# A change to a kernel

A Trainium2 kernel in raw Bass. Each change is traced through the code before it is run; then its result is given, and at the end why.

## The inputs

From the reference program:

~~~python
D_MODEL = 1024
BATCH = 1
SEQ = 1024
DEPTH = 1
CTX_LEN = 256
GRID_W = 64
D_MIX = D_MODEL
D_CONV = D_MIX // 2
D_RWKV = D_MIX - D_CONV
RWKV_HEAD = 64
RWKV_HEADS = D_RWKV // RWKV_HEAD
W_LORA = 64
A_LORA = 64
G_LORA = 128
N_DIR = 2
D_FF = ((8 * D_MODEL // 3 + 127) // 128) * 128
PROJ = 3 * D_CONV + 3 * D_RWKV + W_LORA + A_LORA + G_LORA
RMS_EPS = 1e-6
GN_EPS = 64e-5
DECAY_SCALE = math.exp(-0.5)
HEAD_DIM = 64
FOX_HEADS = 8
SB_HEADS = 4
POOL_GROUPS = 4
POOL_WINDOWS = (2, 4, 8, 16)
POOL_GROUP_DIM = 64
FOX_W = FOX_HEADS * HEAD_DIM
SB_W = SB_HEADS * HEAD_DIM
POOL_W = POOL_GROUPS * POOL_GROUP_DIM
D_MIX_2 = FOX_W + POOL_W + SB_W
Q_BLOCK = 128
EPS = 1e-6
NEG = -1e30
IN_SPLITS = (
    FOX_W, FOX_W, FOX_W, FOX_W,
    FOX_HEADS,
    POOL_W, POOL_W,
    SB_W, SB_W, SB_W, SB_W,
)
D_IN = sum(IN_SPLITS)
_drawn_inputs = setup_inputs
def setup_inputs(seed=0):
    out = dict(first_inputs(seed))
    for name, value in second_inputs(seed + 1).items():
        if name != "x":
            out[name + "_2"] = value
    return out
def setup_inputs(seed=0):
    import zlib
    import numpy as np
    out = dict(_drawn_inputs(seed))
    spreads = {}
    factors = {'ctx': 8.0,
     'c_ctx': 8.0,
     'ada_b': 3.484,
     'rw_w0': 2.736,
     'rw_w_up': 7.157,
     'rw_k_k': 8.0,
     'rw_k_a': 7.414,
     'rw_ln_g': 4.995,
     'rw_ln_b': 8.0,
     'ffn_conv_b': 8.0,
     'norm_g_2': 5.069,
     'q_norm_g_2': 8.0,
     'k_norm_g_2': 8.0,
     'pool_scale_2': 8.0}
    for name, (base, spread) in spreads.items():
        noise = np.random.default_rng([zlib.crc32(name.encode()), seed]).standard_normal(out[name].shape)
        drawn = base * np.exp(spread * noise) if base else spread * noise
        out[name] = __import__('jax').numpy.asarray(drawn.astype(out[name].dtype))
    for name, factor in factors.items():
        out[name] = (out[name] * factor).astype(out[name].dtype)
    return out
~~~

## The kernel

This version passes the check below. Parts that the changes do not touch are left out, as marked.

~~~python
import numpy as np
import concourse.bass as bass
import concourse.mybir as mybir
from contextlib import ExitStack
F32 = mybir.dt.float32
F32R = mybir.dt.float32r
BF16 = mybir.dt.bfloat16
ALU = mybir.AluOpType
ACT = mybir.ActivationFunctionType
P = 128
D = 1024
KD = D // P
SEQ, CTX = 1024, 256
TOK = CTX + SEQ
# ... lines 15 to 17 left out
NFF = 22
# ... lines 19 to 26 left out
BANK = 512
# ... lines 28 to 71 left out
def projections(nc, d, t):
    NADA = 16 * P
    GADA = KD
    ROOT_SHIFT = 10
    SLOTS_ADA = 3
# ... lines 77 to 111 left out
    before = {name: old for name, old, _ in TILES}
# ... lines 113 to 120 left out
    with ExitStack() as st:
        sem = Sems(nc, st, "b_")
        sb = lambda n, s, dt=F32: st.enter_context(nc.sbuf_tensor("b_" + n, s, dt))
        raw = t["raw_in"]
        with nc.sbuf_tensor("b_ada_in", [P, SLOTS_ADA, NADA], F32) as ada_in:
# ... lines 126 to 130 left out
        gain = sb("gain", [P, 2, KD])
# ... lines 132 to 147 left out
        ps = [st.enter_context(nc.psum_tensor(f"b_ps{n}", [P, BANK], F32)) for n in range(8)]
# ... lines 149 to 269 left out
        def _(pe):
# ... lines 271 to 292 left out
            def first_dense(names, g):
# ... lines 294 to 298 left out
                for k in K_ORDER:
                    pe.wait_ge(sem("h_lo"), KD * g + k + 1)
                    for x in names:
                        w_hi, w_lo = weights(slot[(x, 0)])
# ... lines 303 to 513 left out
                act.wait_ge(sem("gain"), 1)
# ... lines 515 to 806 left out
                a.then_inc(sem("gain"), 1)
                dve.wait_ge(sem("gain"), 1)
# ... lines 809 to 907 left out
def scan(nc, d, t):
# ... lines 909 to 916 left out
    with ExitStack() as st:
        sem = Sems(nc, st, "c_")
        sb = lambda n, s, dt=F32: st.enter_context(nc.sbuf_tensor("c_" + n, s, dt))
# ... lines 920 to 992 left out
                done = sem(f"w1_raw{n}") if n < 3 else t["ahead"](f"w1_{n}")
# ... lines 994 to 1278 left out
        def _(dve):
# ... lines 1280 to 1312 left out
            def dot(out, left, right_t, negate):
                rows, cols, js = left.shape[1], *right_t.shape[1:]
                prod = mul[:, 0:rows * cols * js].rearrange("p (i k j) -> p i k j", i=rows, k=cols)
# ... lines 1316 to 1331 left out
            def blocks(T, part):
# ... lines 1333 to 1364 left out
                if part == 2:
                    dot(turned(w[:, low]), n12, t22[:, low], False)
                    dve.sem_inc(sem("w_last"), 1)
                    dot(u12[:, low], u11[:, low, low], w[:, :, low], True)
                if part == 3:
                    dot(u12[:, top], u11[:, top], w, True)
                    dve.sem_inc(sem("ui"), 1)
# ... lines 1372 to 1397 left out
        def _(pool):
# ... lines 1399 to 1402 left out
            for k in range(KD // 2):
# ... lines 1404 to 1406 left out
                nc.gpsimd.tensor_tensor(hc[:, k, 1], hc[:, k, 1].bitcast(F32), hc[:, k, 0].bitcast(F32), ALU.subtract).then_inc(sem("hc_lo"), 1)
            for n in range(3):
# ... lines 1409 to 1411 left out
                nc.gpsimd.tensor_tensor(w1_lo[:, n], w1_raw[:, n % 2], w1_hi[:, n].bitcast(F32), ALU.subtract).then_inc(sem("w1_lo"), 1)
def mix_up(nc, d, t):
    G = range(2)
    CONV = KD // 2
    PLAIN = 2
# ... lines 1417 to 1422 stand in the diff
        hc, h2, x1, y = t["hc"], t["h2"], t["x"], t["y"]
        hi, lo = t["h2_hi"], t["h2_lo"]
        w1_raw, w1_hi, w1_lo = t["w1_raw"], t["w1_hi"], t["w1_lo"]
        w2_raw, w2_hi, w2_lo = t["w2_raw"], t["w2_hi"], t["w2_lo"]
        with ExitStack() as early:
            at_first = lambda n, s: early.enter_context(nc.sbuf_tensor("e_" + n, s, F32))[:]
            at_first("y_place", [P, PAIRS, SEQ])
            at_first("w1_place", [P, 8, CONV, P])
            sq, rstd = at_first("sq", [P, 2, SEQ]), at_first("rstd", [P, 2, SEQ])
            g_up, sg = at_first("g_up", [P, CH]), at_first("sg", [P, SEQ])
        raw = sb("raw_up", [P, 2, KD, P])
        main_hi, main_lo = sb("main_hi", [P, 4, CONV, P], F32R), sb("main_lo", [P, 4, CONV, P], F32R)
        with ExitStack() as norming:
            squared, total = (norming.enter_context(nc.sbuf_tensor("e_" + n, [P, 2, BANK], F32))[:] for n in ("squared", "total"))
        late_hi, late_lo = sb("late_hi", [P, 2, CONV, P], F32R), sb("late_lo", [P, 2, CONV, P], F32R)
# ... lines 1438 to 1440 left out
        with nc.sbuf_tensor("e_whole0", [P, KD, BANK], F32) as whole0:
            whole = [whole0[:], t["whole1"]]
        t_lo_of = sb("t_lo0", [P, KD, BANK], F32R)[:], t["t_lo1"]
        gain = sb("gain", [P, KD])
        means, vars_, gates = (st.enter_context(nc.psum_tensor("e_" + n, [P, 2 * BANK], F32)) for n in ("means", "vars", "gates"))
# ... lines 1446 to 1448 left out
        NB = len(banks)
        acc = vars_[:].rearrange("p (h w) -> p h w", w=GRID_W)
        A11, S1, S2, S3, A12, S4, A22 = range(7)
        w_hi = {A11: main_hi[:, 0], S1: main_hi[:, 1], A12: main_hi[:, 2], A22: main_hi[:, 3], S3: late_hi[:, 0], S4: late_hi[:, 1], S2: t["s2_hi"]}
        w_lo = {A11: main_lo[:, 0], S1: main_lo[:, 1], A12: main_lo[:, 2], A22: main_lo[:, 3], S3: late_lo[:, 0], S4: late_lo[:, 1], S2: t["s2_lo"]}
        a_of = {A11: raw[:, 0, 0:CONV], A12: raw[:, 0, CONV:KD], S1: raw[:, 1, 0:CONV], A22: raw[:, 1, CONV:KD]}
        a21 = a_of[S1]
        sums_w = t["sums_w"]
        source = {**{n: a_of[n] for n in (A11, A12, A22)}, S1: sums_w[:, 0], S2: sums_w[:, 1], S3: sums_w[:, 2], S4: sums_w[:, 3]}
        FIRST = (A11, A12, S1, A22)
# ... lines 1459 to 1467 left out
        PRODUCTS = [(A11, b_of(top, 0)), (S1, (t_hi[T1], t_lo[T1])), (S2, (t_hi[T2], t_lo[T2])), (S3, (t_hi[T3], t_lo[T3])),
                    (A12, b_of(low, 0)), (S4, b_of(low, 1)), (A22, (t_hi[T4], t_lo[T4]))]
        READ_BY = ("p1c", "u4", "u2", "c22", "c11", "c12", "c21")
        P1, P5, P6, P7, P2, P3, P4 = range(7)
        made_by = {slot: n + 1 for n, (slot, _) in enumerate(PRODUCTS)}
        base = lambda i: 4 * PLAIN + 7 * (i - PLAIN)
        bank_of = lambda i, n: banks[(7 * (i - PLAIN) + n) % NB]
# ... lines 1475 to 1480 stand in the diff
        as_rows = lambda ap: ap.rearrange("p (h w) -> p h w", w=GRID_W)
        shift = t["mod"][:, 0, 24:32]
        bonus = [hi_lo.bitcast(F32) for hi_lo in (h2[:, CONV + j, 1] for j in range(PAIRS))]
        block = st.enter_context(nc.Block())
        @block.sync
        def _(sp):
# ... lines 1487 to 1518 left out
            def load_up(i):
                sp.wait_ge(sem(f"w_lo{A22}"), i)
                sp.dma_start(raw[:], d["w_ffn"][i]).then_inc(sem("raw"), 16)
            def store(i):
                sp.wait_ge(sem("z"), i + 1)
                sp.dma_start(d["zs"][i], z[:]).then_inc(sem("stored") if i < NFF - 2 else t["ahead"]("z_stored"), 16)
            load_up(1)
            for i in range(1, NFF):
                if i + 1 < NFF:
                    load_up(i + 1)
                else:
                    sp.wait_ge(sem(f"w_lo{S4}"), made(S4, NFF - 1))
                    sp.wait_ge(sem("prod"), base(NFF - 1) + made_by[S2])
                    for s in range(2):
                        sp.dma_start(t["raw_down"][:, s], d["w_down"][s][:, 0:NFF // 2]).then_inc(t["ahead"](f"down{s}"), 16)
                    sp.wait_ge(sem(f"w_lo{A22}"), made(A22, NFF - 1))
                    sp.wait_ge(sem("stored"), 16 * 4)
                    for m in range(2):
                        sp.dma_start(t["z_ahead"][m], d["zs"][2 * m:2 * m + 2, :, cols(0)].rearrange("n p c -> p n c")).then_inc(t["ahead"](f"z{m}"), 16)
                store(i - 1)
            sp.wait_ge(sem("stored"), 16 * (NFF - 2))
        @block.tensor
        def _(pe):
# ... lines 1542 to 1619 left out
            for n, (s, g) in enumerate(UP_FIRST):
                for slot in ((A11, A12), (S1, A22))[s]:
                    pe.wait_ge(sem(f"w_lo{slot}"), 1)
# ... lines 1623 to 1631 left out
                mm.then_inc(sem("prod"), 1)
            def plain_turn(i):
                for s in range(2):
                    for g in G:
# ... lines 1636 to 1639 left out
                        for slot in ((A11, A12), (S1, A22))[s]:
                            pe.wait_ge(sem(f"w_lo{slot}"), made(slot, i))
# ... lines 1642 to 1646 left out
                        mm.then_inc(sem("prod"), 1)
# ... lines 1648 to 1657 left out
            def product_of(i, n):
                slot, (x_hi, x_lo) = PRODUCTS[n]
                pe.wait_ge(sem(f"w_lo{slot}"), made(slot, i))
# ... lines 1661 to 1666 left out
                mm.then_inc(sem("prod"), 1)
# ... lines 1668 to 1672 left out
        def _(act):
            A = nc.scalar.activation
            def w1_high(n):
                act.wait_ge(t["ahead"](f"w1_{n}") if n < 5 else sem(f"w1_raw{n}"), 16)
                act.wait_ge(sem("part"), 2 * (n - 3) + 2)
                A(w1_hi[:, n % 3], w1_raw[:, n % 2], ACT.Copy).then_inc(sem("w1_hi"), 1)
            def w2_high(n):
                act.wait_ge(sem(f"w2_raw{n % 2}"), 16 * (n // 2 + 1))
                A(w2_hi[:, n], w2_raw[:, n % 2], ACT.Copy).then_inc(sem("w2_hi"), 1)
# ... lines 1682 to 1697 left out
            def mix_high(j):
                act.wait_ge(sem("gated"), j + 1)
                A(hi[:, CONV + j], y[:, j], ACT.Copy).then_inc(sem("mix_hi"), 1)
# ... lines 1701 to 1712 left out
            def normed_high(g, k):
# ... lines 1714 to 1716 left out
                A(hi[:, k, cols(g)], whole[g][:, k], ACT.Copy).then_inc(sem("n_hi"), 1)
            def t_high(n):
# ... lines 1719 to 1721 left out
                A(t_hi[n], t_whole[n], ACT.Copy).then_inc(sem(f"t_hi{n}"), 1)
# ... lines 1723 to 1750 left out
            def up_high(slot, i):
# ... lines 1752 to 1755 left out
                else:
                    act.wait_ge(sem("sum_w"), 4 * (i - PLAIN) + (S1, S2, S3, S4).index(slot) + 1)
                if i == PLAIN and slot in (S3, S4):
                    act.wait_ge(sem("pre"), 2 * KD)
                if 1 <= i <= PLAIN and slot in FIRST:
                    at = {A11: 3, A12: 3, S1: 4, A22: 4}[slot] if i == 1 else 4 + {A11: 2, A12: 2, S1: 4, A22: 4}[slot]
                    act.wait_ge(sem("prod"), at)
                elif i > PLAIN:
                    act.wait_ge(sem("prod"), base(i - 1) + made_by[slot])
                A(w_hi[slot], a_of[slot] if i < PLAIN else source[slot], ACT.Copy).then_inc(sem(f"w_hi{slot}"), 1)
            def grid_first(i, g):
                act.wait_ge(sem("prod"), (1 + 2 * g, 4 + 1 + g)[i])
                if i:
                    act.wait_ge(sem("conv"), 8)
                A(rows_of(g), as_rows(first_ps[i][g]), ACT.Copy).then_inc(sem("grid_first"), 1)
            def val_first(i, g):
                act.wait_ge(sem("prod"), (2 + 2 * g, 4 + 3 + g)[i])
                A(val[g][i], first_ps[i][2 + g], ACT.Copy).then_inc(sem("val_first"), 1)
# ... lines 1774 to 1783 left out
            def first_kept(i):
                act.wait_ge(sem("prod"), base(i) + 1)
                if i > PLAIN:
                    act.wait_ge(sem("c11"), turn(i) - 1)
                A(p1c, bank_of(i, P1), ACT.Copy).then_inc(sem("p1c"), 1)
# ... lines 1789 to 1820 left out
            for slot in (A11, A12):
# ... lines 1822 to 1832 left out
            for slot in (A11, S2, S3):
                up_high(slot, PLAIN)
            first_tap(1)
            for g in G:
# ... lines 1837 to 1847 stand in the diff
                for slot in (S4, A22) if i + 1 < NFF else ():
                    up_high(slot, i + 1)
        @block.gpsimd
        def _(pool):
            TT = nc.gpsimd.tensor_tensor
            def w1_low(n):
                pool.wait_ge(sem("w1_hi"), n - 2)
                TT(w1_lo[:, n % 3], w1_raw[:, n % 2], w1_hi[:, n % 3].bitcast(F32), ALU.subtract).then_inc(sem("w1_lo"), 1)
            def w2_low(n):
                pool.wait_ge(sem("w2_hi"), n + 1)
                TT(w2_lo[:, n], w2_raw[:, n % 2], w2_hi[:, n].bitcast(F32), ALU.subtract).then_inc(sem("w2_lo"), 1)
            def mix_low(j):
                pool.wait_ge(sem("mix_hi"), j + 1)
                TT(lo[:, CONV + j], y[:, j], hi[:, CONV + j].bitcast(F32), ALU.subtract).then_inc(sem("mix_lo"), 1)
            def normed_low(g, k):
                pool.wait_ge(sem("n_hi"), KD * g + k + 1)
                TT(lo[:, k, cols(g)], whole[g][:, k], hi[:, k, cols(g)].bitcast(F32), ALU.subtract).then_inc(sem("n_lo1"), 1)
            def up_low(slot, i):
                pool.wait_ge(sem(f"w_hi{slot}"), made(slot, i))
                TT(w_lo[slot], a_of[slot] if i < PLAIN else source[slot], w_hi[slot].bitcast(F32), ALU.subtract).then_inc(sem(f"w_lo{slot}"), 1)
            def sum_w(slot, i):
# ... lines 1869 to 1872 left out
                if slot == S2:
                    pool.wait_ge(sem("sum_w"), at + 1)
                    TT(sums_w[:, 1], sums_w[:, 0], a_of[A11], ALU.subtract).then_inc(sem("sum_w"), 1)
                if slot == S3:
                    TT(sums_w[:, 2], a_of[A11], a21, ALU.subtract).then_inc(sem("sum_w"), 1)
                if slot == S4:
                    pool.wait_ge(sem("sum_w"), at + 2)
                    TT(sums_w[:, 3], a_of[A12], sums_w[:, 1], ALU.subtract).then_inc(sem("sum_w"), 1)
            def t_low(n):
# ... lines 1882 to 1884 left out
                TT(t_lo[n], t_whole[n], t_hi[n].bitcast(F32), ALU.subtract).then_inc(sem(f"t_lo{n}"), 1)
# ... lines 1886 to 1914 left out
            up_low(A11, PLAIN)
            up_low(S2, PLAIN)
            sum_w(S3, PLAIN)
            up_low(S3, PLAIN)
            sum_w(S4, PLAIN)
            for slot in (S1, A12, S4, A22):
                up_low(slot, PLAIN)
            for i in range(PLAIN + 1, NFF):
                sum_w(S1, i)
                sum_w(S2, i)
                up_low(A11, i)
                sum_w(S3, i)
                up_low(S1, i)
# ... lines 1928 to 1933 stand in the diff
            def centred(j):
                dve.wait_ge(sem("p_mean"), j + 1)
                STT(out=y[:, j], in0=means[:], scalar=-1.0 / HEAD, in1=y[:, j], op0=ALU.mult, op1=ALU.add).then_inc(sem("centred"), 1)
# ... lines 1937 to 1970 left out
            def normed_low(g, k):
                dve.wait_ge(sem("n_hi"), KD * g + k + 1)
                TT(lo[:, k, cols(g)], whole[g][:, k], hi[:, k, cols(g)].bitcast(F32), ALU.subtract).then_inc(sem("n_lo0"), 1)
# ... lines 1974 to 1976 left out
            def t_sum(n):
                if n == T1:
                    all_low(0)
                    dve.wait_ge(sem("shifted"), KD + CONV)
                    TT(t_whole[T1], whole[1][:, 0:CONV], whole[0][:, 0:CONV], ALU.subtract).then_inc(sem(f"t_whole{T1}"), 1)
                if n == T3:
                    all_low(1)
                    dve.wait_ge(sem(f"t_whole{T1}"), 1)
                    TT(t_whole[T3], whole[1][:, CONV:KD], whole[1][:, 0:CONV], ALU.subtract).then_inc(sem(f"t_whole{T3}"), 1)
                if n == T2:
                    dve.wait_ge(sem(f"t_whole{T3}"), 1)
                    TT(t_whole[T2], whole[1][:, CONV:KD], t_whole[T1], ALU.subtract).then_inc(sem(f"t_whole{T2}"), 1)
                if n == T4:
                    dve.wait_ge(sem(f"t_whole{T2}"), 1)
                    TT(t_whole[T4], whole[0][:, CONV:KD], t_whole[T2], ALU.subtract).then_inc(sem(f"t_whole{T4}"), 1)
            def t_low(n):
# ... lines 1993 to 1995 left out
                TT(t_lo[n], t_whole[n], t_hi[n].bitcast(F32), ALU.subtract).then_inc(sem(f"t_lo{n}"), 1)
# ... lines 1997 to 2007 left out
            def sum_u2(i):
                dve.wait_ge(sem("prod"), base(i) + 1 + P6)
# ... lines 2010 to 2012 left out
                TT(u2, p1c, bank_of(i, P6), ALU.add).then_inc(sem("u2"), 1)
            def sum_u4(i):
# ... lines 2015 to 2017 left out
                TT(u4, u2, bank_of(i, P5), ALU.add).then_inc(sem("u4"), 1)
            def sum_u3(i):
                dve.wait_ge(sem("prod"), base(i) + 1 + P7)
                dve.wait_ge(sem("z"), i - 1)
                TT(val_of(0, i), u2, bank_of(i, P7), ALU.add).then_inc(sem("u3"), 1)
            def c22(i):
                dve.wait_ge(sem("u4"), turn(i))
                TT(val_of(1, i), u4, bank_of(i, P7), ALU.add).then_inc(sem("c22"), 1)
            def c11(i):
                dve.wait_ge(sem("prod"), base(i) + 1 + P2)
                dve.wait_ge(sem("conv"), 8 * i)
                TT(rows_of(0), as_rows(p1c), as_rows(bank_of(i, P2)), ALU.add).then_inc(sem("c11"), 1)
            def c12(i):
                dve.wait_ge(sem("prod"), base(i) + 1 + P3)
                dve.wait_ge(sem("conv"), 8 * i)
                TT(rows_of(1), as_rows(u4), as_rows(bank_of(i, P3)), ALU.add).then_inc(sem("c12"), 1)
            def c21(i):
                dve.wait_ge(sem("prod"), base(i) + 1 + P4)
                dve.wait_ge(sem("u3"), turn(i))
                TT(val_of(0, i), val_of(0, i), bank_of(i, P4), ALU.add).then_inc(sem("c21"), 1)
            def gated_up(i):
                dve.wait_ge(sem("silu"), i + 1)
                if i:
                    dve.wait_ge(sem("stored"), 16 * i)
                if i >= PLAIN:
                    dve.wait_ge(sem("c21"), turn(i))
                    dve.wait_ge(sem("c22"), turn(i))
                else:
                    dve.wait_ge(sem("val_first"), 2 * i + 2)
# ... lines 2047 to 2052 stand in the diff
            add_conv(0, 1)
            centred(2)
            normed(0)
            add_conv(1, 0)
# ... lines 2057 to 2078 left out
            STT(out=gain[:], in0=t["mod"][:, 0, 32:40], scalar=1.0, in1=t["v_norm2_g"], op0=ALU.add, op1=ALU.mult).then_inc(sem("gain"), 1)
# ... lines 2080 to 2084 left out
            dve.wait_ge(sem("gain"), 1)
# ... lines 2086 to 2111 left out
            gated_up(0)
            t_low(T3)
            for i in range(PLAIN, NFF):
# ... lines 2115 to 2119 left out
                taps(i - 1, range(6, 7))
                sum_u4(i)
                taps(i - 1, range(7, 8))
# ... lines 2123 to 2134 stand in the diff
    PART = NFF // 2
    G0 = [(0, 0, 0), (0, 1, 0), (0, 0, 1), (0, 1, 1)] + [(0, j, b) for j in range(2, KD) for b in range(2)]
    UNITS = G0 + [(1, j, b) for _, j, b in G0]
    NU, NG = len(UNITS), len(G0)
    z_hi, z_lo, z_raw, raw = mem["z_hi"], mem["z_lo"], mem["z_raw"], t["raw_down"]
    stage, r1, r3 = mem["stage"], mem["r1"], mem["r3"]
# ... lines 2141 to 2148 stand in the diff
    bank_of = lambda g, j: ps[2] if (g, j) == (1, 1) else ps[(j + (g and j > 1)) % 2]
    ps, sums_ps = mem["ps"], mem["sums_ps"]
    cols = lambda g: slice(BANK * g, BANK * (g + 1))
    final_g = t["v_final_g"]
    squared, total = stage[0:2], stage[2:4]
    def load_w(sp, n):
        g, j, b = UNITS[n]
        sp.wait_ge(sem("w_lo0"), (n - 2) // 2 + 1) if n % 2 == 0 else sp.wait_ge(sem("w_lo1"), (n - 2) // 2 + 1)
        sp.dma_start(raw[:, n % 2], d["w_down"][j][:, PART * b:PART * (b + 1)]).then_inc(sem(f"w_raw{n % 2}"), 16)
    def load_z(sp, m):
        g, j = m // ZT, m % ZT
        if m >= 4:
            sp.wait_ge(sem("z_lo"), m - 3)
        sp.dma_start(z_places[m % 4], d["zs"][2 * j:2 * j + 2, :, cols(g)].rearrange("n p c -> p n c")).then_inc(sem(f"z_raw{m % 4}"), 16)
    grid, acc, act_g, last = t["grid"], t["conv_sum"], mem["gated"], NFF - 1
    beyond = [h[0].rearrange("p k c -> p (k c)")[:, 2 * PART * P:2 * PART * P + 2 * BANK].bitcast(F32).rearrange("p (n c) -> p n c", c=BANK)
              for h in (h_hi, h_lo)]
    z_places = [z_raw[:, 0], z_raw[:, 1]] + beyond
    z_raw_of = lambda m: t["z_ahead"][m] if m < 2 else z_places[m % 4]
    def taps_late(dve, part):
        for tap in part:
            if tap > 1:
                dve.wait_ge(sem("conv_late"), tap - 1)
            STT(out=acc, in0=grid[:, tap // 3:tap // 3 + GRID_H, tap % 3:tap % 3 + GRID_W],
                scalar=t["v_ffn_conv_w"][:, last + tap * NFF:last + tap * NFF + 1], in1=acc, op0=ALU.mult, op1=ALU.add).then_inc(sem("conv_late"), 1)
# ... lines 2174 to 2180 left out
    def store_late(sp):
# ... lines 2182 to 2184 left out
        sp.wait_ge(t["ahead"]("z_stored"), 16)
# ... lines 2186 to 2192 left out
    def sync(sp):
# ... lines 2194 to 2208 left out
        for n in range(6, NG + 2):
# ... lines 2210 to 2214 left out
        load_w(sp, NG + 2)
        for m in range(6, 8):
            load_z(sp, ZT + m)
        load_w(sp, NG + 3)
        for m in range(8, ZT - 1):
            load_z(sp, ZT + m)
        load_w(sp, NG + 4)
        load_z(sp, 2 * ZT - 1)
        for n in range(NG + 5, NG + 14):
            load_w(sp, n)
        for n in range(NG + 14, NU):
            for p in range(2):
                store_x3(sp, 0, 2 * (n - NG - 14) + p)
            load_w(sp, n)
    def unit(pe, n, k):
        g, j, b = UNITS[n]
        s, f = w_slot(n), PART * b + k
        for i, (w, y) in enumerate(((w_hi, z_hi), (w_hi, z_lo), (w_lo, z_hi))):
            mm = nc.tensor.matmul(bank_of(g, j), w[s][:, k], y[:, f], start=(f == 0 and i == 0), stop=(f == NFF - 1 and i == 2))
        if k == PART - 1:
            mm.then_inc(sem("unit"), 1)
        elif g == 0 and j == KD - 1:
            mm.then_inc(sem("z_free"), 1)
    def unit_there(pe, n):
        g, j, b = UNITS[n]
        pe.wait_ge(sem(f"w_lo{n % 2}"), n // 2 + 1)
# ... lines 2241 to 2244 left out
    def z_there(pe, g, f):
        pe.wait_ge(sem("z_lo"), g * ZT + f // 2 + 1)
# ... lines 2247 to 2250 left out
        for a in range(2):
            mm = nc.tensor.matmul(sums_ps[a], t["c_ones"], total[a], start=True, stop=True)
        mm.then_inc(sem("sums"), 1)
# ... lines 2254 to 2262 stand in the diff
            for n in range(NG * g + 4, NG * g + NG):
                unit_there(pe, n)
                for k in range(PART):
                    unit(pe, n, k)
                if n == NG + 6:
                    square_sums(pe, 0)
    def split_z(act, m):
        g, j = m // ZT, m % ZT
        if m < 2:
            act.wait_ge(t["ahead"](f"z{m}"), 16)
        else:
            act.wait_ge(sem(f"z_raw{m % 4}"), 16 * ((m - 2) // 4 + 1))
        if g:
            if j < ZT - 1:
                act.wait_ge(sem("z_free"), 2 * j + 2 if 2 * j + 1 < PART else 2 * j + 1)
            else:
                act.wait_ge(sem("unit"), NG)
        nc.scalar.activation(z_hi[:, 2 * j:2 * j + 2], z_raw_of(m), ACT.Copy).then_inc(sem("z_hi"), 1)
    def split_w(act, n):
        if n < 2:
            act.wait_ge(t["ahead"](f"down{n}"), 16)
        else:
            act.wait_ge(sem(f"w_raw{n % 2}"), 16 * (n // 2))
        if w_before(n) is not None:
            act.wait_ge(sem("unit"), w_before(n) + 1)
        nc.scalar.activation(w_hi[w_slot(n)], raw[:, n % 2], ACT.Copy).then_inc(sem("w_hi"), 1)
    def squares(act, g, k):
        act.wait_ge(sem("added"), g * KD + k + 1)
        if k == 0:
            act.wait_ge(sem("z_lo"), 2 * ZT)
# ... lines 2293 to 2296 left out
        for a in range(2):
            mm = nc.scalar.activation((squared if k else total)[a], x[:, k, cols(g)], ACT.Square, scale=final_g[:, k:k + 1] if a else 1.0)
# ... lines 2299 to 2308 left out
            nc.scalar.activation(r, r, ACT.Ln, scale=1.0 / D, bias=t["c_eps"]).then_inc(sem("ln1"), 1)
        act.wait_ge(sem(f"ln{a}"), g + 1)
        nc.scalar.activation(r, r, ACT.Exp, scale=-0.5).then_inc(sem(("r1", "r3")[a]), 1)
    def high(act, g, k):
# ... lines 2313 to 2322 stand in the diff
        split_z(act, 5)
        split_w(act, 3)
        for m in range(6, 9):
            split_z(act, m)
        silu_late(act)
        for m in range(9, ZT):
            split_z(act, m)
        for n in range(4, NG):
            split_w(act, n)
        split_w(act, NG)
        for m in range(3):
            split_z(act, ZT + m)
        split_w(act, NG + 1)
        for m in range(3, 5):
            split_z(act, ZT + m)
        split_w(act, NG + 2)
        for m in range(5, 7):
            split_z(act, ZT + m)
        split_w(act, NG + 3)
        for m in range(7, ZT - 1):
            split_z(act, ZT + m)
        split_w(act, NG + 4)
# ... lines 2345 to 2354 left out
        split_w(act, NG + 9)
        for k in range(4):
            high(act, 0, k)
        split_w(act, NG + 10)
        for k in range(4, KD):
            high(act, 0, k)
        split_w(act, NG + 11)
        for k in range(3):
            squares(act, 1, k)
        split_w(act, NG + 12)
        for k in range(3, 5):
            squares(act, 1, k)
        split_w(act, NG + 13)
        squares(act, 1, 5)
        for n in range(NG + 14, NU):
            split_w(act, n)
        squares(act, 1, 6)
    def scalar_tail(act):
        squares(act, 1, KD - 1)
        for a in range(2):
            root(act, 1, a)
        for k in range(KD):
# ... lines 2377 to 2383 stand in the diff
    TT, STT = nc.vector.tensor_tensor, nc.vector.scalar_tensor_tensor
    def low_z(dve, m):
        j = m % ZT
        dve.wait_ge(sem("z_hi"), m + 1)
        TT(z_lo[:, 2 * j:2 * j + 2], z_raw_of(m), z_hi[:, 2 * j:2 * j + 2].bitcast(F32), ALU.subtract).then_inc(sem("z_lo"), 1)
    def add(dve, g, j):
        dve.wait_ge(sem("unit"), UNITS.index((g, j, 1)) + 1)
        if j == 0:
            dve.wait_ge(sem(f"x_in{g}"), 64)
        xs = x[:, j, cols(g)]
        STT(out=xs, in0=bank_of(g, j), scalar=t["mod"][:, 0, 40 + j:41 + j], in1=xs, op0=ALU.mult, op1=ALU.add).then_inc(sem("added"), 1)
# ... lines 2395 to 2415 left out
    def normed(dve, g, k):
        if k >= 4:
            low_there(dve, g, k - 4)
        STT(out=stage[k % 4], in0=x[:, k, cols(g)], scalar=gain[:, k:k + 1], in1=r3, op0=ALU.mult, op1=ALU.mult).then_inc(sem("h"), 1)
    def low(dve, g, k):
        dve.wait_ge(sem("h_hi"), g * KD + k + 1)
        TT(h_lo[g][:, k], stage[k % 4], h_hi[g][:, k].bitcast(F32), ALU.subtract).then_inc(sem("h_lo"), 1)
    def gpsimd_tail(pool):
        for k in range(1, KD, 2):
            pool.wait_ge(sem("h_hi"), KD + k + 1)
            nc.gpsimd.tensor_tensor(h_lo[1][:, k], stage[k % 4], h_hi[1][:, k].bitcast(F32), ALU.subtract).then_inc(sem("h_lo_pool"), 1)
    def x3(dve, g, k):
        STT(out=x[:, k, cols(g)], in0=x[:, k, cols(g)], scalar=final_g[:, k:k + 1], in1=r1, op0=ALU.mult, op1=ALU.mult).then_inc(sem("x3"), 1)
    def norm_out(dve, g):
# ... lines 2430 to 2436 left out
                normed(dve, g, k + 3)
        if g == 0:
            add(dve, 1, 4)
# ... lines 2440 to 2453 stand in the diff
        low_z(dve, 9)
        low_z(dve, 10)
        for j in range(KD - 1):
            add(dve, 0, j)
        for m in range(ZT, ZT + 7):
            low_z(dve, m)
        add(dve, 0, KD - 1)
        for m in range(ZT + 7, 2 * ZT):
            low_z(dve, m)
        dve.wait_ge(sem("gain"), 1)
# ... lines 2464 to 2487 left out
def attention(nc, d, t):
# ... lines 2489 to 2523 left out
    with ExitStack() as st:
        sem = Sems(nc, st, "g_")
        sb = lambda n, s, dt=F32: st.enter_context(nc.sbuf_tensor("g_" + n, s, dt))
        x, raw_down = t["x"], t["raw_down"]
        raw = raw_down[:, :, 0:KD]
        w_hi, w_lo = ([t["w_2"][:, :, 2 * P * i + P * a:2 * P * i + P * (a + 1)] for i in range(2)] for a in range(2))
        with nc.sbuf_tensor("g_z_hi", [P, NFF, BANK], F32R) as z_hi:
            z_hi = z_hi[:]
        h1_hi, h1_lo = sb("h1_hi", [P, KD, BANK], F32R), sb("h1_lo", [P, KD, BANK], F32R)
        out_hi, out_lo = sb("out_hi", [P, SEQ], F32R)[:], sb("out_lo", [P, SEQ], F32R)[:]
        gs0 = sb("gs0", [P, SEQ])
        h0_hi = sb("h0_hi", [P, KD, BANK], F32R)
# ... lines 2536 to 2545 stand in the diff
        with nc.sbuf_tensor("g_sq_lo", [P, 2, SEQ], F32R) as sq_lo:
            pass
        sq, rstd = sb("sq", [P, 2, SEQ]), sb("rstd", [P, 2, SEQ])
# ... lines 2549 to 2553 left out
        ident_b, strict_b = (raw_down[:, 1, KD + 1].bitcast(BF16)[:, P * a:P * (a + 1)] for a in range(2))
        causal_b = t["c_negstrict"].bitcast(BF16)[:, 0:P]
        ot = raw_down[:, 1, KD]
        qg8 = sb("qg8", [P, 1])
        wpool = raw_down[:, 0, KD:KD + 2]
        sc, px = logits, pt[:].rearrange("p x b c -> p x (b c)")
        ps = [st.enter_context(nc.psum_tensor(f"g_ps{n}", [P, BANK], F32)) for n in range(2)]
        pb = [st.enter_context(nc.psum_tensor(f"g_pb{n}", [P, 2 * BANK], F32)) for n in range(3)]
        ahead_bank = [ps[1][:], pb[0][:, 0:BANK], pb[0][:, BANK:2 * BANK], ps[0][:]]
        turned = [pb[2][:, 0:BANK], pb[2][:, BANK:2 * BANK]]
# ... lines 2564 to 2570 stand in the diff
        acc = [None] * 3 + [sq[:, 0], sq[:, 1], rstd[:, 0], rstd[:, 1], v[:]]
        acc_part = lambda j, g: acc[j][:, cols(g)] if j >= 3 else x[:, 2 * j + g, BANK:SEQ]
        out_at = lambda p: out[:, p // 4, P * (p % 4):P * (p % 4 + 1)]
        halves = lambda ap: ap.rearrange("p (g c) -> p g c", g=2)
        final_bank = [pb[b][:, cols(g)] for b in range(2) for g in range(2)]
        NAHEAD = chunk[("t0", 1)] + 1
        block = st.enter_context(nc.Block())
        @block.sync
        def _(sp):
# ... lines 2580 to 2596 left out
            def load_sums(m):
# ... lines 2598 to 2600 left out
                sp.dma_start(negc[:], d["cums"][2 * m:2 * m + 2].unsqueeze(0).broadcast_to([P, 2, SEQ])).then_inc(sem("negc"), 16)
            down["sync"](sp)
            for w in range(2):
                sp.wait_ge(down["sem"](f"w_lo{w}"), down["units"] // 2)
                sp.dma_start(raw[:, w], d["w2"][w]).then_inc(t["ahead"](f"w2_{w}"), 16)
# ... lines 2606 to 2660 left out
                    pe.wait_ge(sem("read"), c - 3 if c <= NAHEAD else c)
# ... lines 2662 to 2686 left out
                pe.wait_ge(sem("read"), chunk[(f"v{m}", g)] + 1)
# ... lines 2688 to 2704 left out
                    pe.wait_ge(sem("read"), chunk[(f"k{n}", p // 4)] + 1)
# ... lines 2706 to 2751 left out
                    pe.wait_ge(sem("read"), len(CHUNKS))
# ... lines 2753 to 2792 left out
            pe.wait_ge(sem("read"), NAHEAD)
# ... lines 2794 to 2820 left out
        def _(act):
            A = nc.scalar.activation
            def split_hi(w):
                if w < 2:
                    act.wait_ge(t["ahead"](f"w2_{w}"), 16)
# ... lines 2826 to 2831 left out
                A(w_hi[w % 2], raw[:, w % 2], ACT.Copy).then_inc(sem("hi"), 1)
# ... lines 2833 to 2836 left out
            def gate(n, g, dst):
                src = there(n, g)
                A(dst[:, cols(g)], src, ACT.Tanh, scale=0.5)
                A(sq[:, 0, cols(g)], src, ACT.Copy).then_inc(sem("read"), 1)
# ... lines 2841 to 2851 left out
                      ).then_inc(sem("read"), 1)
# ... lines 2853 to 2859 left out
            def read_after(m, p):
                if p >= 6:
                    g = p - 6
                    A(vt[m % 2][:, 4 * g:4 * g + 4].rearrange("p b c -> p (b c)"), there(f"t{m}", g), ACT.Copy).then_inc(sem("read"), 1)
                elif p >= 2 and m < FOX:
                    x, g = p // 4, p % 2
                    A(rstd[:, x, cols(g)], there(("sq", "sk")[x] + str(m), g), ACT.Copy).then_inc(sem("read"), 1)
                    if g == 1:
                        act.wait_ge(sem("read"), chunk[(("sq", "sk")[x] + str(m), 1)] + 1)
# ... lines 2869 to 2879 left out
            def split_out(o):
# ... lines 2881 to 2883 left out
                A(halves(out_hi), out, ACT.Copy).then_inc(sem("out_hi"), 1)
            def split_m3(g):
                act.wait_ge(sem("gated"), LAST * QT + 4 * (g + 1))
                A(m_hi[g][:, MIX[2 + LAST]], out[:, g], ACT.Copy).then_inc(sem("m3_hi"), 1)
# ... lines 2888 to 2894 left out
            act.wait_ge(down["sem"]("x3_stored"), 64)
# ... lines 2896 to 2902 left out
            def read_px(j, g):
                A(px[:, j, cols(g)], there(PX[j], g), ACT.Copy).then_inc(sem("read"), 1)
            read_ff(0)
            read_px(0, 0)
            act.wait_ge(down["sem"]("w_lo1"), down["units"] // 2)
            A(ident_b, ident, ACT.Copy).then_inc(sem("masks"), 1)
            A(strict_b, t["c_negstrict"], ACT.Copy).then_inc(sem("masks"), 1)
            act.wait_ge(sem("masks"), 2)
            A(causal_b, t["c_negcausal"], ACT.Copy).then_inc(sem("masks"), 1)
# ... lines 2912 to 2914 left out
            act.wait_ge(sem("read"), 3)
# ... lines 2916 to 2965 left out
            pool.wait_ge(down["sem"]("w_lo0"), down["units"] // 2)
# ... lines 2967 to 3004 left out
                dve.wait_ge(sem("read"), chunk[(FF, 1)] + 1)
# ... lines 3006 to 3013 left out
                dve.wait_ge(sem("read"), chunk[(PX[j], 1)] + 1)
# ... lines 3015 to 3027 left out
                dve.wait_ge(sem("read"), chunk[(n, g)] + 1)
# ... lines 3029 to 3035 left out
                    dve.wait_ge(down["sem"]("x3_stored"), 128)
# ... lines 3037 to 3041 left out
                dve.wait_ge(sem("read"), chunk[(f"{AT[p][0]}{m}", g)] + 1)
# ... lines 3043 to 3068 left out
                    dve.wait_ge(sem("negc"), 16 * (n + 1))
# ... lines 3070 to 3177 left out
def program(nc):
# ... lines 3179 to 3181 left out
    with ExitStack() as whole:
        ahead = Sems(nc, whole, "ahead_")
# ... lines 3184 to 3198 left out
        with ExitStack() as mixer:
# ... lines 3200 to 3204 left out
            with ExitStack() as st:
                t["raw_in"] = keep(st, "raw_in", [P, KD, P])
                t["c_row"] = keep(st, "c_row", [P, D])
                with nc.sbuf_tensor("h_spare", [P, 2, KD, TOK], F32) as spare:
# ... lines 3209 to 3212 left out
        with ExitStack() as rest:
            keep(rest, "line_rest", [P, 24], side="right")
            with nc.sbuf_tensor("x", [P, KD, SEQ], F32, side="right") as x:
                t["x"] = x[:]
            t["w_2"] = keep(rest, "w_2", [P, KD, SEQ], F32R, side="right")
            with ExitStack() as st:
# ... lines 3219 to 3223 left out
                with ExitStack() as up:
# ... lines 3225 to 3230 left out
                    with nc.sbuf_tensor("whole1", [P, KD, BANK], F32, side="right") as whole1:
# ... lines 3232 to 3243 left out
    before = [s < u, s > u]
# ... lines 3245 to 3301 left out
~~~

## The check

Each version is built for the chip and then run in the instruction-level simulator with its race detector on. The run must end, and the outputs must be finite and agree with the reference within bounds. A version can fail by a data race, a semaphore race, a deadlock, NaN or inf, wrong values, a read of memory that it has not written, or a refusal by the build. The simulator fills memory that was never written with NaN and refuses most reads of bytes that still belong to an earlier tile. The race detector takes semaphore waits and drains, with what follows from them, as order. Queue order serves between TensorE's matmuls and transposes, except in the row-tile case below; on another engine it does not order a compute instruction's write after an earlier compute instruction's read, whatever the distance. It also counts as data races, when nothing orders them, two engines on one PSUM bank and 32-partition quadrant, reads included; two matmuls from different row tiles of one tiling mode into one bank and quadrant; and two Pool instructions in which different Q7 cores both read or both write the same 16 partitions, the cores being counted from each operand's start partition. A wait on an engine's compute instruction covers its earlier compute instructions. Most reads of SBUF or PSUM bytes last written under another tensor's name are refused, padding included.

## Change 1, to the kernel above

~~~diff
--- before.py
+++ after.py
@@ -1417,6 +1417,7 @@
     ROWS = GRID_H // 2
     cols = lambda g: slice(BANK * g, BANK * (g + 1))
     UP_FIRST = [(0, 0), (1, 0), (0, 1), (1, 1)]
+    FIRST_AT = 672
     with ExitStack() as st:
         sem = Sems(nc, st, "e_")
         sb = lambda n, s, dt=F32: st.enter_context(nc.sbuf_tensor("e_" + n, s, dt))
@@ -1475,6 +1476,10 @@
         p1c, u2, u4 = (t["combine"][:, n] for n in range(3))
         val = [[t["combine"][:, 3 + 2 * g + n] for n in range(2)] for g in G]
         t["conv_sum"] = acc
+        first_rows = t["t_lo1"].rearrange("p k c -> p (k c)")[:, FIRST_AT:FIRST_AT + NFF * P]
+        t["w_first"] = [first_rows[:, NFF // 2 * P * a:NFF // 2 * P * (a + 1)].rearrange("p (k c) -> p k c", c=P) for a in range(2)]
+        z_first_hi = [h2[:, 0, a].rearrange("p (n c) -> p n c", c=BANK) for a in range(2)]
+        z_first_lo = late_hi[:].rearrange("p a k c -> p (a k c)").rearrange("p (n c) -> p n c", c=BANK)
         t["z_ahead"] = [raw[:, m].rearrange("p k c -> p (k c)").rearrange("p (n c) -> p n c", c=BANK) for m in range(2)]
         val_of = lambda g, i: x1[:, g, BANK:SEQ] if i == NFF - 1 else val[g][i % 2]
         rows_of = lambda g: grid[:, 1 + ROWS * g:1 + ROWS * (g + 1), 1:1 + GRID_W]
@@ -1837,11 +1842,24 @@
                 val_first(1, g)
             for slot in (S1, A12, S4, A22):
                 up_high(slot, PLAIN)
+            def first_weight_high():
+                act.wait_ge(t["ahead"]("down0"), 16)
+                act.wait_ge(sem("prod"), base(NFF - 1) + made_by[S3])
+                A(t["w_first"][0], t["raw_down"][:, 0], ACT.Copy).then_inc(t["ahead"]("w_first_hi"), 1)
+            def first_z_high(m):
+                act.wait_ge(t["ahead"](f"z{m}"), 16)
+                act.wait_ge(sem("prod"), base(NFF - 1) + made_by[A11])
+                A(z_first_hi[m], t["z_ahead"][m], ACT.Copy).then_inc(t["ahead"]("z_first_hi"), 1)
             for i in range(PLAIN, NFF):
                 first_kept(i)
                 for slot in (A11, S1, S2) if i + 1 < NFF else ():
                     up_high(slot, i + 1)
+                if i == NFF - 1:
+                    first_weight_high()
+                    first_z_high(0)
                 silu(i - 1)
+                if i == NFF - 1:
+                    first_z_high(1)
                 for slot in (S3, A12) if i + 1 < NFF else ():
                     up_high(slot, i + 1)
                 first_tap(i)
@@ -1928,6 +1946,8 @@
                 sum_w(S4, i)
                 for slot in (S2, S3, A12, S4, A22):
                     up_low(slot, i)
+            pool.wait_ge(t["ahead"]("w_first_hi"), 1)
+            TT(t["w_first"][1], t["raw_down"][:, 0], t["w_first"][0].bitcast(F32), ALU.subtract).then_inc(t["ahead"]("w_first_lo"), 1)
         @block.vector
         def _(dve):
             TT, STT = nc.vector.tensor_tensor, nc.vector.scalar_tensor_tensor
@@ -2047,6 +2067,10 @@
                 for g in G:
                     a = TT(z[:, cols(g)], act_g[:, cols(g)], val_of(g, i), ALU.mult)
                 a.then_inc(sem("z"), 1)
+            def first_z_low():
+                dve.wait_ge(t["ahead"]("z_first_hi"), 1)
+                dve.wait_ge(sem("prod"), base(NFF - 1) + made_by[S4])
+                TT(z_first_lo, t["z_ahead"][0], z_first_hi[0].bitcast(F32), ALU.subtract).then_inc(t["ahead"]("z_first_lo"), 1)
             centred(0)
             centred(1)
             add_conv(0, 0)
@@ -2123,12 +2147,11 @@
                 sum_u3(i)
                 taps(i - 1, range(8, 9))
                 c22(i)
-                if i == NFF - 1:
-                    gated_up(i - 1)
                 c11(i)
                 c12(i)
-                if i < NFF - 1:
-                    gated_up(i - 1)
+                if i == NFF - 1:
+                    first_z_low()
+                gated_up(i - 1)
             c21(NFF - 1)
 def ffn_down(nc, d, t, sem, mem):
     HALVES, ZT = 2, NFF // 2
@@ -2141,8 +2164,8 @@
     h_hi, h_lo, x, gain = mem["h_hi"], mem["h_lo"], t["x"], mem["gain"]
     first_hi, first_lo = ([h[0].rearrange("p k c -> p (k c)")[:, PART * P * i:PART * P * (i + 1)].rearrange("p (k c) -> p k c", c=P)
                            for i in range(2)] for h in (h_hi, h_lo))
-    w_hi = [mem["w_hi"][:, i] for i in range(2)] + first_hi
-    w_lo = [mem["w_lo"][:, i] for i in range(2)] + first_lo
+    w_hi = [t["w_first"][0], mem["w_second"][:, 0]] + first_hi
+    w_lo = [t["w_first"][1], mem["w_second"][:, 1]] + first_lo
     SLOT = [0, 1, 2, 3] + [n % 2 for n in range(4, NG - 1)] + [2, 1, 0, 3, 2] + [(n + 1) % 2 for n in range(NG + 4, NU)]
     w_slot = lambda n: SLOT[n]
     w_before = lambda n: max((m for m in range(n) if SLOT[m] == SLOT[n]), default=None)
@@ -2254,9 +2277,13 @@
     def tensor(pe):
         for g in range(HALVES):
             for b in range(2):
+                lead = 4 if g == b == 0 else 0
                 for j in range(2):
                     unit_there(pe, NG * g + 2 * b + j)
-                for k in range(PART):
+                    for k in range(lead):
+                        z_there(pe, g, PART * b + k)
+                        unit(pe, NG * g + 2 * b + j, k)
+                for k in range(lead, PART):
                     z_there(pe, g, PART * b + k)
                     for j in range(2):
                         unit(pe, NG * g + 2 * b + j, k)
@@ -2313,10 +2340,12 @@
         act.wait_ge(sem("h"), g * KD + k + 1)
         nc.scalar.activation(h_hi[g][:, k], stage[k % 4], ACT.Copy).then_inc(sem("h_hi"), 1)
     def scalar(act):
-        split_w(act, 0)
-        split_z(act, 0)
+        act.wait_ge(t["ahead"]("w_first_hi"), 1)
+        act.sem_inc(sem("w_hi"), 1)
+        act.wait_ge(t["ahead"]("z_first_hi"), 2)
+        act.sem_inc(sem("z_hi"), 2)
         split_w(act, 1)
-        for m in range(1, 4):
+        for m in range(2, 4):
             split_z(act, m)
         split_z(act, 4)
         split_w(act, 2)
@@ -2377,7 +2406,7 @@
             high(act, 1, k)
     def gpsimd(pool):
         for n in range(NU):
-            if n != 1:
+            if n > 1:
                 pool.wait_ge(sem("w_hi"), n + 1)
                 nc.gpsimd.tensor_tensor(w_lo[w_slot(n)], raw[:, n % 2], w_hi[w_slot(n)].bitcast(F32),
                                         ALU.subtract).then_inc(sem(f"w_lo{n % 2}"), 1)
@@ -2440,14 +2469,19 @@
         for k in range(KD):
             x3(dve, g, k)
     def vector(dve):
-        TT(gain, final_g, t["v_norm_g_2"], ALU.mult).then_inc(sem("gain"), 1)
-        taps_late(dve, range(1, 3))
-        low_z(dve, 0)
+        dve.wait_ge(t["ahead"]("w_first_lo"), 1)
+        dve.sem_inc(sem("w_lo0"), 1)
+        dve.wait_ge(t["ahead"]("z_first_lo"), 1)
+        dve.sem_inc(sem("z_lo"), 1)
+        low_z(dve, 1)
         dve.wait_ge(sem("w_hi"), 2)
         TT(w_lo[1], raw[:, 1], w_hi[1].bitcast(F32), ALU.subtract).then_inc(sem("w_lo1"), 1)
-        for m in range(1, 7):
+        taps_late(dve, range(1, 2))
+        for m in range(2, 7):
             low_z(dve, m)
-            taps_late(dve, range(m + 2, m + 3))
+            taps_late(dve, range(m, m + 1))
+        taps_late(dve, range(7, 9))
+        TT(gain, final_g, t["v_norm_g_2"], ALU.mult).then_inc(sem("gain"), 1)
         low_z(dve, 7)
         low_z(dve, 8)
         gated_late(dve)
@@ -2536,10 +2570,11 @@
         v = sb("v", [P, SEQ])
         negc = sb("negc", [P, 2, SEQ])
         h0_lo = sb("h0_lo", [P, KD, BANK], F32R)
-        gain = sb("gain", [P, 4 * KD])[:, 0:KD]
         with ExitStack() as early:
             at_first = lambda n, s: early.enter_context(nc.sbuf_tensor("g_" + n, s, F32R))[:]
-            z_lo, down_hi, down_lo = at_first("z_lo", [P, NFF, BANK]), at_first("down_hi", [P, 2, NFF // 2, P]), at_first("down_lo", [P, 2, NFF // 2, P])
+            z_lo, w_second = at_first("z_lo", [P, NFF, BANK]), at_first("w_second", [P, 2, NFF // 2, P])
+            at_first("w_first", [P, 2, NFF // 2, P])
+            gain = early.enter_context(nc.sbuf_tensor("g_gain", [P, KD], F32))[:]
         q, k = ([sb(f"{n}{i}", [P, SEQ]) for i in range(2)] for n in "qk")
         vt = [sb(f"vt{i}", [P, QT, P]) for i in range(2)]
         gs = [gs0, sb("gs1", [P, SEQ])]
@@ -2564,7 +2599,7 @@
         piece = lambda n: negc[:, n // 2, BANK * (n % 2):BANK * (n % 2 + 1)]
         h_hi, h_lo, ident = [h0_hi[:], h1_hi[:]], [h0_lo[:], h1_lo[:]], t["c_ident"]
         down = ffn_down(nc, d, t, Sems(nc, st, "f_"), {
-            "z_hi": z_hi, "z_lo": z_lo, "z_raw": negc[:].rearrange("p s (n c) -> p s n c", c=BANK), "w_hi": down_hi, "w_lo": down_lo,
+            "z_hi": z_hi, "z_lo": z_lo, "z_raw": negc[:].rearrange("p s (n c) -> p s n c", c=BANK), "w_second": w_second,
             "stage": [piece(n) for n in range(4)], "r1": v[:, 0:BANK], "r3": v[:, BANK:SEQ], "h_hi": h_hi, "h_lo": h_lo, "gain": gain, "gated": v[:],
             "ps": [pb[1][:, cols(g)] for g in range(2)] + [ps[0][:]], "sums_ps": turned})
         m_hi, m_lo = h_hi, h_lo
~~~

### Trace

1. The hunks.
- `FIRST_AT = 672`.
- New views: `t["w_first"][0..1]` inside `t["t_lo1"]`, `z_first_hi` on `h2[:, 0, a]`, `z_first_lo` on `late_hi`.
- ScalarE: `first_weight_high`, `first_z_high(0/1)` in trip 21; new semaphores `w_first_hi`, `z_first_hi`.
- Pool: a last subtract into `w_first[1]`, raising `w_first_lo`.
- VectorE: `first_z_low`, raising `z_first_lo`; `gated_up(20)` moves behind `c11`, `c12`.
- `ffn_down`: weight slot 0 is `w_first`, slot 1 is `w_second`.
- PE: four leading `k` per unit for `g == b == 0`.
- ScalarE: `split_w(0)`, `split_z(0)`, `split_z(1)` replaced by waits and `sem_inc` on `w_hi`, `z_hi`.
- Pool skips `n = 0`.
- VectorE: `sem_inc` on `w_lo0`, `z_lo`; taps reordered; the `gain` product moved later.
- `attention`: `down_hi`/`down_lo` become `w_second` plus a placeholder `g_w_first`; `gain` moves into `early`.

2. Shapes. `t_lo1` pairs with `t_lo0` of `[P, KD, BANK]`, 4096 elements. `first_rows` spans 672 to 672 + 2816 = 3488, in bounds. Each half is 1408 = 11 × 128, the shape of `raw_down[:, 0]`. `late_hi` is 2 × 4 × 128 = 1024 = 2 × 512. `h2[:, 0, a]` is 1024 wide if `h2` is `[P, KD, 2, SEQ]`, as `bonus` suggests. All destinations are SBUF, so Pool's operands are legal; the fp32-to-F32R forms equal those of `up_low` and `split_w`.

3. Does `first_weight_high` overwrite `t_lo1` while PE still reads it? `base(21) = 8 + 7 × 19 = 141`. `made_by`: A11 1, S1 2, S2 3, S3 4, A12 5, S4 6, A22 7. The wait is `prod >= 145`, so products P1, P5, P6, P7 of the last trip are done. With `CONV × BANK` = 2048 per half, the range 672 to 3488 touches both halves of `t_lo1`. A22 reads `t_lo[T4]` at count 148, after the wait. Safety needs `t_lo1` to hold two of T1, T2, T3 and not T4. The map from `t_lo` to `t_lo_of` is in lines left out; this stays open.

4. Does `first_z_high(m)` overwrite live data? It waits `prod >= 142`: A11 with `b_of(top, 0)` is done. For `a = 0, 1` the target is `h2[:, 0, 0]` and `h2[:, 0, 1]`, the high and low rows of `k = 0` over both column groups. Later products read `b_of(low, 0)` and `b_of(low, 1)`, rows that the name places at `CONV:KD`, and the T sums. The source `z_ahead[m]` is covered by `act.wait_ge(t["ahead"](f"z{m}"), 16)`. Earlier VectorE and Pool accesses to `h2` precede the products that used it. Closed by the `prod` wait, given that `top` holds `k = 0`.

5. `first_z_low` writes `late_hi`, which holds `w_hi[S3]` and `w_hi[S4]`. It waits `prod >= 147`, which covers the products at 145 and 147. Pool's `up_low(S4, 21)` reads `late_hi[:, 1]`; `product_of` waits `w_lo{slot}` before that product, so the read is ordered through `prod`. Its inputs are covered by `z_first_hi >= 1`.

6. Deadlock in trip 21? ScalarE now waits, before `silu(20)`, for `down0` (SP needs `prod >= 144`) and `prod >= 145`. Products reuse banks through `READ_BY`, fed by `first_kept(21)` (already issued) and VectorE sums. Before `c22(21)` VectorE runs `taps(20)`, which rest on `first_tap(20)` of the previous trip, and `sum_u3` waiting `z >= 20`, made by `gated_up(19)` in trip 20. SP issues the `z_ahead` loads before `store(20)` and needs only `stored >= 64`. `gated_up(20)` waits `silu >= 21`, which follows `first_z_high(0)`; nothing in `first_z_high(0)` depends on `gated_up(20)`. `first_z_low` needs product 147, which `c12` has already awaited. No cycle among printed lines.

7. Moving `gated_up(20)` behind `c11`/`c12` gives trip 21 the order of trips 2 to 20. It reads `val[g][0]` and `act_g`; trip 21 writes `x1[:, g, BANK:SEQ]`. It waits `stored >= 320`, which SP reaches by `store(19)` (i < 20 uses `stored`). Consistent.

8. Names. PE in `ffn_down` reads `z_hi[:, f]` and `z_lo[:, f]`, that is `g_z_hi` and `g_z_lo`. For `f = 0..3` of `z_hi` and `f = 0, 1` of `z_lo` no instruction now writes under those names before the first matmul: the bytes were written as `h2` and `e_late_hi`. Two things must hold: the addresses coincide, and the simulator accepts the read. The check states that most reads of bytes last written under another tensor's name are refused. For the weight, the change avoids this: slot 0 is read through `t["w_first"]`, the same `t_lo1` name that wrote it, and `g_w_first` is only a placeholder. For z it does not: `unit` reads `y[:, f]` with `z_hi = mem["z_hi"]`, which is `nc.sbuf_tensor("g_z_hi", ...)` passed as `"z_hi": z_hi`. No printed line swaps in `z_first_hi`; it is a local of `mix_up` and is not stored in `t`.

9. Running it by hand. After the block starts, ScalarE raises `z_hi` by 2. VectorE raises `z_lo` by 1 and then runs `low_z(dve, 1)`: `z_hi[:, 2:4].bitcast(F32)` is read under `g_z_hi`, last written by `first_z_high(1)` as `h2[:, 0, 1]`. PE passes `unit_there(0)` (`w_lo0 >= 1`) and `z_there(0, 0)` (`z_lo >= 1`) and reads `z_hi[:, 0]` and `z_lo[:, 0]`. The first write under `g_z_hi` to rows 0..3 is `split_z(act, ZT + m)`, in the second half. Whether or not the addresses overlap, the last writer of those bytes carries another tensor's name, or none. The read is refused on every schedule, before any value is compared.

10. Semaphore counts. `z_hi`: 2 from `sem_inc`, then `split_z(2)` makes 3; `low_z(m)` waits m + 1. `w_hi`: 1, then `split_w(1)` makes 2. `w_lo0`: VectorE gives the first count, Pool's `n = 2` gives the second. Pool's `n = 2` waits `w_hi >= 3`; `split_w(2)` waits `w_raw0 >= 16`; `load_w(sp, 2)` waits `w_lo0 >= 1`. So VectorE's increment precedes Pool's. Whether `n = 2` is loaded by `load_w` lies in lines left out. `z_lo` has VectorE alone as source.

11. `gain` now sits in `early` space, later reused by `q`, `k`, `vt`. It is written after `taps_late(7..8)` and read after `dve.wait_ge(sem("gain"), 1)`. The bytes may overlap an earlier tensor; `mix_up` has ended by then. The taps still run 1 to 8 in order with `conv_late` waits.

12. PE lead order. Unit 0 takes k = 0..3 with `start` at f = 0 into `ps[0]`, then unit 1 into `ps[1]`, different banks; the `unit` increments at `k == 10` keep their order.

13. Weighing. Step 3 leaves a possible race on unseen lines. Steps 8 and 9 find a fault certain on every schedule from printed lines: `g_z_hi[:, 0:4]` and `g_z_lo[:, 0:2]` are read with no write under those names. The forecast is a refused read of memory holding another tensor's data, at the start of `ffn_down`.

Verdict before the run: it reads memory that it has not written, or goes out of bounds (chance of passing: 22 in 100).

### Result

The version read memory that it had not written, or went out of bounds.

~~~text
RuntimeError: Attempt to read data for sbuf tensor g_z_hi (id: 122) accessed memory that's potentially conflicting with
  - h2 (line 3219, 
~~~

## Why change 1 failed

Another version passed the same check. Against the failing version:

~~~diff
--- before.py
+++ after.py
@@ -1479,7 +1479,8 @@
         first_rows = t["t_lo1"].rearrange("p k c -> p (k c)")[:, FIRST_AT:FIRST_AT + NFF * P]
         t["w_first"] = [first_rows[:, NFF // 2 * P * a:NFF // 2 * P * (a + 1)].rearrange("p (k c) -> p k c", c=P) for a in range(2)]
         z_first_hi = [h2[:, 0, a].rearrange("p (n c) -> p n c", c=BANK) for a in range(2)]
-        z_first_lo = late_hi[:].rearrange("p a k c -> p (a k c)").rearrange("p (n c) -> p n c", c=BANK)
+        t["z_first_hi"] = z_first_hi
+        t["z_first_lo"] = z_first_lo = late_hi[:].rearrange("p a k c -> p (a k c)").rearrange("p (n c) -> p n c", c=BANK)
         t["z_ahead"] = [raw[:, m].rearrange("p k c -> p (k c)").rearrange("p (n c) -> p n c", c=BANK) for m in range(2)]
         val_of = lambda g, i: x1[:, g, BANK:SEQ] if i == NFF - 1 else val[g][i % 2]
         rows_of = lambda g: grid[:, 1 + ROWS * g:1 + ROWS * (g + 1), 1:1 + GRID_W]
@@ -2252,8 +2253,10 @@
     def unit(pe, n, k):
         g, j, b = UNITS[n]
         s, f = w_slot(n), PART * b + k
-        for i, (w, y) in enumerate(((w_hi, z_hi), (w_hi, z_lo), (w_lo, z_hi))):
-            mm = nc.tensor.matmul(bank_of(g, j), w[s][:, k], y[:, f], start=(f == 0 and i == 0), stop=(f == NFF - 1 and i == 2))
+        row_hi = t["z_first_hi"][f // 2][:, f % 2] if g == 0 and f < 4 else z_hi[:, f]
+        row_lo = t["z_first_lo"][:, f] if g == 0 and f < 2 else z_lo[:, f]
+        for i, (w, y) in enumerate(((w_hi, row_hi), (w_hi, row_lo), (w_lo, row_hi))):
+            mm = nc.tensor.matmul(bank_of(g, j), w[s][:, k], y, start=(f == 0 and i == 0), stop=(f == NFF - 1 and i == 2))
         if k == PART - 1:
             mm.then_inc(sem("unit"), 1)
         elif g == 0 and j == KD - 1:
@@ -2414,7 +2417,8 @@
     def low_z(dve, m):
         j = m % ZT
         dve.wait_ge(sem("z_hi"), m + 1)
-        TT(z_lo[:, 2 * j:2 * j + 2], z_raw_of(m), z_hi[:, 2 * j:2 * j + 2].bitcast(F32), ALU.subtract).then_inc(sem("z_lo"), 1)
+        high = t["z_first_hi"][m] if m < 2 else z_hi[:, 2 * j:2 * j + 2]
+        TT(z_lo[:, 2 * j:2 * j + 2], z_raw_of(m), high.bitcast(F32), ALU.subtract).then_inc(sem("z_lo"), 1)
     def add(dve, g, j):
         dve.wait_ge(sem("unit"), UNITS.index((g, j, 1)) + 1)
         if j == 0:
~~~

The rule comes from the check: most reads of bytes last written under another tensor's name are refused. The change drops `split_z(act, 0)`, `split_z(act, 1)` and `low_z(dve, 0)`. In the earlier kernel these wrote `z_hi[:, 0:4]` and `z_lo[:, 0:2]` under `g_z_hi` and `g_z_lo` before any read.

`first_z_high(m)` now writes that data through `h2[:, 0, a]`, and `first_z_low` writes through `late_hi`. `sem_inc(sem("z_hi"), 2)` and `sem_inc(sem("z_lo"), 1)` then release the readers. `low_z(dve, 1)` still reads `z_hi[:, 2:4]`, and `unit` still reads `y[:, f]` of `g_z_hi` from `f = 0`. The message names `g_z_hi` against `h2` but no instruction, so the refused read is likely one of these two.

The repair stores both views in `t`. `unit` takes `row_hi` from `t["z_first_hi"]` for `g == 0 and f < 4`, and `row_lo` from `t["z_first_lo"]` for `g == 0 and f < 2`. `low_z` takes `high` from `t["z_first_hi"][m]` for `m < 2`. Readers now use the writer's own view, so they read the bytes under the name that wrote them; the same edit removes the `g_z_lo` misread.

If rows 0 to 3 of `g_z_hi` coincide with `h2[:, 0]`, and rows 0 and 1 of `g_z_lo` with `late_hi`, only the checker objects and the repair changes no address. Not all of the allocations are printed, so harm on a chip is unsettled (not run).

The trace in hindsight. Steps 8 and 9 decided it, by the right cause. Step 6 is false in "needs only `stored >= 64`": the `z_ahead` loads also follow `sp.wait_ge(sem(f"w_lo{A22}"), made(A22, NFF - 1))`, the `w_lo{S4}` wait and `prod >= 144`. The second fault named, the read of `g_z_lo[:, 0:2]`, is absent from the passing version, which reads `t["z_first_lo"]`. The possible race on `t_lo1` in step 3 concerns lines that the passing version keeps, and its race detector accepted them. Steps 3, 4 (`b_of`, `top`), 10 (the load of `n = 2`) and 11 ("`mix_up` has ended") rested on left-out lines.

To carry over. When a producer is moved into an earlier phase and writes through a view of another tensor, list every reader of those rows and check that each reads through the writer's view. A `sem_inc` that stands in for the removed producer restores the count but not a write under the old name.
